# A change to a kernel

A Trainium2 kernel in raw Bass for eight cores. Each change is traced through the code before it is run; then its result is given, and at the end why.

## The inputs

From the reference program:

~~~python
D_MODEL = 1024
BATCH = 4
SEQ = 8192
DEPTH = 2
NORM_EPS = 1e-5
N_EVEN = (DEPTH + 1) // 2
N_ODD = DEPTH // 2
POOL_WINDOWS = (2, 4, 8, 16)
N_POOL_GROUPS = len(POOL_WINDOWS)
POOL_WIDTH = D_MODEL
POOL_GC = POOL_WIDTH // N_POOL_GROUPS
CONV_WIDTH = D_MODEL
CONV_K = 3
EVEN_WIDTH = POOL_WIDTH + CONV_WIDTH
EVEN_IN = POOL_WIDTH + 3 * CONV_WIDTH + EVEN_WIDTH
HEAD_DIM = 64
N_HEADS = D_MODEL // HEAD_DIM
N_KV_HEADS = 2
GROUP = N_HEADS // N_KV_HEADS
ATTN_WIDTH = N_HEADS * HEAD_DIM
KV_WIDTH = N_KV_HEADS * HEAD_DIM
ODD_IN = ATTN_WIDTH + 2 * KV_WIDTH + ATTN_WIDTH
WINDOW = 128
Q_BLOCK = 128
ROPE_THETA = 500000.0
ROT_DIMS = HEAD_DIM // 4
def setup_inputs(seed: int = 0) -> dict:
    key = jax.random.key(seed)
    ks = jax.random.split(key, 16)
    nrm = jax.random.normal
    f32 = jnp.float32
    x = nrm(ks[0], (BATCH, SEQ, D_MODEL), f32)
    positions = jnp.broadcast_to(jnp.arange(SEQ, dtype=jnp.int32), (BATCH, SEQ))
    norm_g = 1.0 + 0.02 * nrm(ks[1], (DEPTH, D_MODEL), f32)
    w_in_even = nrm(ks[2], (N_EVEN, D_MODEL, EVEN_IN), f32) * D_MODEL ** -0.5
    w_pool = nrm(ks[3], (N_EVEN, N_POOL_GROUPS, POOL_GC, POOL_GC), f32) * POOL_GC ** -0.5
    pool_scale = 1.0 + 0.02 * nrm(ks[4], (N_EVEN, POOL_WIDTH), f32)
    conv_w = nrm(ks[5], (N_EVEN, CONV_K, CONV_WIDTH), f32) * CONV_K ** -0.5
    w_out_even = nrm(ks[6], (N_EVEN, EVEN_WIDTH, D_MODEL), f32) * EVEN_WIDTH ** -0.5
    w_in_odd = nrm(ks[7], (N_ODD, D_MODEL, ODD_IN), f32) * D_MODEL ** -0.5
    b_in_odd = 0.02 * nrm(ks[8], (N_ODD, ODD_IN), f32)
    attn_sinks = nrm(ks[9], (N_ODD, N_HEADS), f32)
    w_out_odd = nrm(ks[10], (N_ODD, ATTN_WIDTH, D_MODEL), f32) * ATTN_WIDTH ** -0.5
    b_out_odd = 0.02 * nrm(ks[11], (N_ODD, D_MODEL), f32)
    final_norm_g = 1.0 + 0.02 * nrm(ks[12], (D_MODEL,), f32)
    return {"x": x, "positions": positions, "norm_g": norm_g,
            "w_in_even": w_in_even, "w_pool": w_pool, "pool_scale": pool_scale,
            "conv_w": conv_w, "w_out_even": w_out_even,
            "w_in_odd": w_in_odd, "b_in_odd": b_in_odd, "attn_sinks": attn_sinks,
            "w_out_odd": w_out_odd, "b_out_odd": b_out_odd,
            "final_norm_g": final_norm_g}
~~~

## The kernel

This version passes the check below. Parts that the changes do not touch are left out, as marked.

~~~python
from contextlib import ExitStack
import numpy as np
import concourse.bass as bass
import concourse.mybir as mybir
from concourse.bass_utils import run_bass_kernel_spmd
F32 = mybir.dt.float32
BF16 = mybir.dt.bfloat16
I32 = mybir.dt.int32
AF = mybir.ActivationFunctionType
ALU = mybir.AluOpType
AX = mybir.AxisListType
NCORES = 8
# ... lines 13 to 24 left out
TILE_BLOCKS = [list(range(4 * i, 4 * i + 4)) for i in range(7)] + [[28], [29, 30, 31, 32]]
# ... lines 26 to 29 left out
NT1 = 8
NB1 = 32
# ... lines 32 to 36 left out
C_BZ = 57
C_INVF = 65
C_NEG = 66
C_MHALF = 67
C_KV = 68
NCST = 70
R_BOUT = 0
R_FG = 1024
NROW = 2048
# ... lines 46 to 48 left out
W1_K, W1_V, W1_Q, W1_Z, W1_O = 0, 1, 2, 10, 18
class Signal:
# ... lines 51 to 58 left out
    def inc(self, key):
        self.n += self.step
        self.at[key] = self.n
        return self.sem, self.step
    def of(self, key):
# ... lines 64 to 75 stand in the diff
    + ["wl%d" % i for i in range(15)] + ["hs%d" % i for i in range(8)] + ["ys%d" % i for i in range(2)]
    + ["yl%d" % i for i in range(8)] + ["tq%d" % i for i in range(2)] + ["tk%d" % i for i in range(2)]
    + ["qd%d" % i for i in range(8)] + ["qr%d" % i for i in range(2)]
    + ["xk%d" % i for i in range(2)]
)
def layer0_steps():
    steps = []
    first = TILE_BLOCKS[0]
    for pair in (first[:2], first[2:], ["h"]):
        for what in ("n0s", "n0y", "n0T"):
            steps += [(what, 0, b) for b in pair]
    late = []
    for i, blocks in enumerate(TILE_BLOCKS):
# ... lines 89 to 97 left out
        rest = nxt[2:]
# ... lines 99 to 101 left out
        for st, b in enumerate(blocks):
# ... lines 103 to 107 left out
            if rest_T:
                steps.append(rest_T.pop(0))
            if st >= 2:
                steps.append(("n1T", i, blocks[st - 2]))
            if st >= 1:
                steps.append(("n1y", i, blocks[st - 1]))
        steps += rest_T
        late = [[("n1s", i, blocks[-1])] + ([("n1T", i, blocks[-2])] if len(blocks) > 1 else [])
                + [("n1y", i, blocks[-1])], [("n1T", i, blocks[-1])]]
        if not nxt:
            for part in late:
# ... lines 119 to 171 stand in the diff
            orders[eng].append((now + lag, no, (name, i, j)))
    return {eng: [step for _, _, step in sorted(steps)] for eng, steps in orders.items()}
def build():
    sig = {name: Signal() for name in COMPUTE}
    sig.update({name: Signal(16) for name in DMAS})
    bank_of = {}
    write_program(sig, bank_of)
    return write_program(sig, bank_of)
def custom_ap(ap, dims):
    return type(ap)(tensor=ap.tensor, offset=ap.offset, ap=dims)
def write_program(sig, bank_of):
    nc = bass.Bass("TRN2", target_bir_lowering=False)
    stack = ExitStack()
    for name, s in sig.items():
        s.bind(stack.enter_context(nc.semaphore("s_" + name)))
    mm = sig["mm"]
# ... lines 188 to 199 left out
    rowc_d = din("rowc", [128, NROW])
# ... lines 201 to 204 left out
    y1_d = nc.dram_tensor("y1d", [NB0, 128, 1024], BF16, kind="Internal").ap()
    q_d = nc.dram_tensor("qd", [2, 128, 8, 512], BF16, kind="Internal").ap()
    tab_d = nc.dram_tensor("tabd", [24, TL], F32, kind="Internal").ap()
    def sbuf(where, name, shape, dt):
        return where.enter_context(nc.sbuf_tensor(name, shape, dt))
# ... lines 210 to 216 stand in the diff
    frs = sbuf(stack, "frs", [128, 32], F32)
    a0 = ExitStack()
    we = sbuf(a0, "we", [128, 48, 1024], BF16)
# ... lines 220 to 226 left out
    SW = [sbuf(a0, "SW%d" % i, [128, 512], F32) for i in range(2)]
# ... lines 228 to 235 left out
    a1 = ExitStack()
    w1 = sbuf(a1, "w1", [128, 26, 1024], BF16)
    yL = sbuf(a1, "yL", [128, 2, 4, 8, 128], BF16)
    tq = sbuf(a1, "tq", [128, 2, 512], F32)
    tk = sbuf(a1, "tk", [32, 2, 512], F32)
    rt = sbuf(a1, "rt", [128, 4, 512], F32)
# ... lines 242 to 248 stand in the diff
    nm = sbuf(a1, "nm", [128, 2, 16], F32)
    dm = sbuf(a1, "dm", [128, 2, 16], F32)
    es = sbuf(a1, "es", [128, 2, 16], F32)
    mx = sbuf(a1, "mx", [128, 2, 4], F32)
    den = sbuf(a1, "den", [128, 4, 4], F32)
    P = sbuf(a1, "P", [128, 2, 2, 8, 128], BF16)
    PF = sbuf(a1, "PF", [128, 2, 8, 128], BF16)
    PU = sbuf(a1, "PU", [128, 2, 8, 128], BF16)
    PL = sbuf(a1, "PL", [128, 2, 8, 128], BF16)
# ... lines 258 to 266 stand in the diff
    a1.close()
    ps = stack.enter_context(nc.psum_tensor("ps", [128, 8, 512], F32))
    def col(i):
        return cst[:, i:i + 1]
    def we_chunk(kind, idx, part):
        if kind == "B":
            return we[:, 4 * idx + part, :]
        return we[:, 32 + 8 * part + idx, :]
# ... lines 275 to 280 left out
    order = [(s[0][1], s[2]) for s in l0 if s[0] in ("n0s", "n1s")]
    for no, who in enumerate(order):
# ... lines 283 to 290 left out
    def unit_free(i, k):
        no = unit_no(i, k) - 2
# ... lines 293 to 301 left out
    def layer0_done(e):
        for b in range(25, 33):
            e.wait_ge(*sig["hs%d" % (b % 8)].of(b))
        e.wait_ge(*sig["ys1"].of(31))
        e.wait_ge(*sig["ys0"].of(32))
        e.wait_ge(*sig["ybf"].of(("1", 32)))
        e.wait_ge(*sig["bmul"].of((LAST0, 7)))
        e.wait_ge(*sig["abig"].of(last_unit))
        e.wait_ge(*sig["wtail"].of(last_unit))
# ... lines 311 to 313 left out
    def _(e):
        e.dma_start(out=cst[:], in_=cst_d).then_inc(*sig["cstd"].inc(0))
        e.dma_start(out=SU[0][:, 0:264].bitcast(I32), in_=pos16).then_inc(*sig["posd"].inc(0))
        def load_x(b):
            if b != "h" and b >= 8:
                e.wait_ge(*sig["ybf"].of(("1", b - 8)))
                if b > 8:
                    e.wait_ge(*sig["hs%d" % (b % 8)].of(b - 8))
            if b == 7:
                e.wait_ge(*sig["ybf"].of(("0", "h")))
            e.dma_start(out=h[:, hslot[b], :], in_=x_ext[HIST + 128 * b:HIST + 128 * b + 128, :]).then_inc(
                *sig["x%d" % hslot[b]].inc(b))
        for b in TILE_BLOCKS[0]:
            load_x(b)
        e.dma_start(out=h[0:16, 7, :], in_=x_ext[0:16, :]).then_inc(*sig["xh"].inc(0))
# ... lines 329 to 334 stand in the diff
                e.wait_ge(*sig["resid"].of((0, b, 1)))
                e.dma_start(out=h1_d[128 * (b - 1):128 * b, :], in_=h[:, hslot[b], :]).then_inc(
                    *sig["hs%d" % hslot[b]].inc(b))
            if what == "n1T":
                e.wait_ge(*sig["y1d"].of(b))
                e.dma_start(out=y1_d[b], in_=y1s[:, b % 2, :]).then_inc(*sig["ys%d" % (b % 2)].inc(b))
            if (what, i, b) == ("unit",) + last_unit:
                e.wait_ge(*mm.of(("z",) + last_unit))
                e.dma_start(out=vec[:], in_=vec_d).then_inc(*sig["vecd"].inc(0))
# ... lines 344 to 346 left out
                for st in range(4):
                    e.wait_ge(*sig["ys%d" % ((1 + st) % 2)].of(1 + st))
                    e.dma_start(out=yL[:, 0, st, :, :].rearrange("p k t -> p (k t)"), in_=y1_d[1 + st]).then_inc(
# ... lines 350 to 382 left out
        for what, i, j in l1["SP"]:
# ... lines 384 to 426 left out
    def _(e):
# ... lines 428 to 447 left out
        def transposes(key, ends, src, banks):
            b = claim(banks, key, *ends)
            p = ps[:, b, :].bitcast(BF16)
            for kc in range(8):
                r = e.transpose(out=p[:, kc * 128:(kc + 1) * 128], in_=src[:, kc * 128:(kc + 1) * 128], identity=identb[:])
            r.then_inc(*mm.inc(key))
        e.wait_ge(*sig["ident"].of(0))
        for what, i, b in l0:
# ... lines 456 to 463 left out
            elif what in ("n0T", "n1T"):
                ly = what[1]
# ... lines 466 to 512 left out
            if what == "op":
                st = TILE_BLOCKS[i].index(b)
# ... lines 515 to 528 left out
        def proj1(key, w, src, n, ends):
            b = claim(proj_bank(), key, *ends)
            wk = w.rearrange("p (k n) -> p k n", k=8)
            for kc in range(8):
                r = e.matmul(out=ps[:, b, 0:n], lhsT=wk[:, kc, :], rhs=src(kc), start=kc == 0, stop=kc == 7)
            r.then_inc(*mm.inc(key))
        def y_tile(i):
            if i < 0:
                return lambda kc: yL[:, 1, 0, kc, :]
            return lambda kc: yL[:, i % 2, :, kc, :]
        arrived = set()
        for what, i, j in layer1_tensor_order():
            n = 128 if i < 0 else 512
            if what in "kqv" and i >= 0 and i not in arrived:
                arrived.add(i)
                for st in range(4):
                    e.wait_ge(*sig["yl%d" % (4 * (i % 2) + st)].of(4 * i + st))
            if what == "k":
                if i < 0:
                    e.wait_ge(*sig["wl2"].of("w1"))
                    e.wait_ge(*sig["yl4"].of(-1))
                proj1(("kl", i), w1[:, W1_K, :], y_tile(i), n, [("kcp", i)])
            if what == "q":
                if i == 0 and j in (0, 4):
                    e.wait_ge(*sig["wl%d" % (3 + j // 4)].of("w1"))
                proj1(("ql", i, j), w1[:, W1_Q + j, :], y_tile(i), n, [("rt", (i, j)) if j < 2 else ("qcp", (i, j))])
# ... lines 555 to 561 stand in the diff
                for st in range(1 if i < 0 else 4):
                    for kc in range(8):
                        lhs = yL[:, 1, 0, kc, :] if i < 0 else yL[:, i % 2, st, kc, :]
# ... lines 565 to 571 stand in the diff
                    e.wait_ge(*(sig["kcy"].of((t - 1, 0)) if t else sig["kad"].of(-1)))
                    e.wait_ge(*sig["kad"].of(t))
                pr = (4 * i + j) % 2
                b = claim([2 * pr, 2 * pr + 1], ("sc", i, j), ("pexp", (i, j)))
                for c2 in range(2):
# ... lines 577 to 587 stand in the diff
                    e.wait_ge(*sig["pu"].of((i, j // 2)))
                    e.wait_ge(*sig["pl"].of((i, j // 2)))
                if st == 0 and j == 0:
                    e.wait_ge(*sig["vd"].of(t))
                    e.wait_ge(*(sig["kcy"].of((t - 1, 1)) if t else sig["vd"].of(-1)))
                b = claim([5], ("pv", i, j), ("nrm", (i, j)))
                for c2 in range(2):
                    for kv in range(2):
                        hh = 4 * (j % 2) + 2 * c2 + kv
                        o = 128 * (2 * c2 + kv)
                        e.matmul(out=ps[:, b, o:o + 65], lhsT=PU[:, u, hh, :], rhs=vaug[:, t % 2, st, kv, :], start=True,
                                 stop=False)
# ... lines 600 to 605 stand in the diff
            if what == "op":
                if i == 0 and j == 0:
                    e.wait_ge(*sig["wl7"].of("w1"))
# ... lines 609 to 618 stand in the diff
        def act(out, in_, func, **kw):
            return e.activation(out=out, in_=in_, func=func, **kw)
        e.wait_ge(*sig["cstd"].of(0))
        e.wait_ge(*sig["ropd"].of("sin"))
        act(SU[0][:, 0:264], SW[0][:, 0:264], AF.Sin).then_inc(*sig["tsin"].inc("sin"))
        act(SU[1][:, 0:264], SW[0][:, 0:264], AF.Sin, scale=-1.0).then_inc(*sig["tsin"].inc("nsin"))
        e.wait_ge(*sig["ropd"].of("cos"))
        act(SW[1][:, 0:264], SZ[0][:, 0:264], AF.Sin).then_inc(*sig["tsin"].inc("cos"))
        e.wait_ge(*sig["tsin"].of("cos"))
# ... lines 628 to 630 left out
        for what, i, b in l0:
            if what in ("n0s", "n1s"):
                ly = what[1]
# ... lines 634 to 645 left out
            if what in ("n0y", "n1y"):
                ly = what[1]
# ... lines 648 to 651 left out
                act(ybuf[0:p, yslot[who], :], h[0:p, hslot[b], :], AF.Copy,
                    scale=rstd[0:p, int(ly), ncol(b):ncol(b) + 1]).then_inc(*sig["ybf"].inc(who))
            if what == "unit":
# ... lines 655 to 658 left out
                if i == 0:
# ... lines 660 to 669 left out
                    hb = bank_of[("hist",) + u]
# ... lines 671 to 683 left out
                else:
                    e.wait_ge(*mm.of(("hc",) + u))
                    e.copy(out=SZ[s][:, 0:n], in_=ps[:, bank_of[("hc",) + u], 0:n]).then_inc(*sig["hcp"].inc(u))
                    e.wait_ge(*sig["cu"].of(u))
                    act(SZ[s][:, 0:n], SU[s][:, 2:2 + n], AF.Copy, scale=col(C_CW + 16 + idx)).then_inc(*sig["v0s"].inc(u))
                    e.wait_ge(*mm.of(("zb",) + u))
                    act(SW[s][:, 0:n], ps[:, bank_of[("zb",) + u], 0:n], AF.Silu).then_inc(*sig["silg"].inc(u))
        for what, i, j in l1["ACT"]:
            n = 128 if i < 0 else 512
            if what == "kc":
                e.wait_ge(*mm.of(("kl", i)))
                if i >= 0:
                    e.wait_ge(*sig["kad"].of(i - 1))
                act(Kc[:, 0:n], ps[:, bank_of[("kl", i)], 0:n], AF.Identity, bias=col(C_BK)).then_inc(*sig["kcp"].inc(i))
            if what == "qc":
                e.wait_ge(*mm.of(("ql", i, j)))
                if i >= 1:
# ... lines 701 to 717 stand in the diff
                    e.wait_ge(*mm.of(("pt", i - 2, j // 2)))
                b = bank_of[("sc", i, j)]
                for c2 in range(2):
                    for kv in range(2):
                        hh = 4 * (j % 2) + 2 * c2 + kv
                        r = act(P[:, i % 2, j // 2, hh, :], ps[:, b + c2, 128 * kv:128 * kv + 128], AF.Exp, scale=0.125,
                                bias=nm[:, i % 2, 4 * j + 2 * c2 + kv:4 * j + 2 * c2 + kv + 1])
                r.then_inc(*sig["pexp"].inc((i, j)))
                if j == 3:
                    e.wait_ge(*sig["dm"].of(i))
                    if i >= 2:
# ... lines 729 to 736 stand in the diff
            if what == "fs":
                e.wait_ge(*sig["resid"].of((1, i, 1)))
                if i >= 1:
# ... lines 740 to 749 stand in the diff
            return e.tensor_tensor(out=out, in0=a, in1=b, op=op)
        def stt(out, a, s, b, op0, op1):
# ... lines 752 to 759 stand in the diff
        def mark(ins, key=None):
            step[0] += 1
            k = key or step[0]
            ins.then_inc(*sig["ropd"].inc(k))
            e.wait_ge(*sig["ropd"].of(k))
        posi = SU[0][:, 0:264].bitcast(I32)
        ki = SU[1][:, 0:264].bitcast(I32)
        ang, tmp, cs = SZ[0][:, 0:264], SZ[1][:, 0:264], SW[0][:, 0:264]
# ... lines 768 to 780 left out
        for what, i, b in l0:
            if what in ("n0T", "n1T"):
                ly = what[1]
# ... lines 784 to 802 left out
            if what == "unit":
# ... lines 804 to 853 left out
                else:
# ... lines 855 to 858 left out
                    e.wait_ge(*sig["cu"].of(u))
                    e.wait_ge(*sig["v0s"].of(u))
                    e.wait_ge(*sig["chead"].of(u))
                    stt(SZ[s][:, 0:n], SU[s][:, 1:1 + n], col(C_CW + 8 + idx), SZ[s][:, 0:n], ALU.mult, ALU.add).then_inc(
                        *sig["v1"].inc(u))
                    e.wait_ge(*sig["v1"].of(u))
                    stt(SZ[s][:, 0:n], SU[s][:, 0:n], col(C_CW + idx), SZ[s][:, 0:n], ALU.mult, ALU.add).then_inc(
                        *sig["v2"].inc(u))
                    e.wait_ge(*sig["silg"].of(u))
                    e.wait_ge(*mm.of(("gb",) + u))
                    tt(SW[s][:, 0:n], ps[:, bank_of[("gb",) + u], 0:n], SW[s][:, 0:n], ALU.mult).then_inc(*sig["gz"].inc(u))
            if what == "op":
                for nh in range(2):
                    e.wait_ge(*mm.of(("op", 0, b, nh)))
                    e.wait_ge(*sig["ybf"].of(("0", b)))
                    hv = h[:, hslot[b], 512 * nh:512 * nh + 512]
# ... lines 875 to 882 stand in the diff
        e.wait_ge(*sig["init1"].of("ns"))
        for what, i, j in l1["DVE"]:
            if what == "rt":
                ba = bank_of[("ql", i, j)]
# ... lines 887 to 892 left out
                stt(rt[:, 2 * j, :], ps[:, ba, :], col(C_BQ + j), tq[:, j, :], ALU.add, ALU.mult).then_inc(
                    *sig["rt"].inc((i, j, 0)))
                stt(rt[:, 2 * j + 1, :], ps[:, ba, :], col(C_BQ + j), tq[:, 1 - j, :], ALU.add, ALU.mult).then_inc(
                    *sig["rt"].inc((i, j)))
            if what == "kd":
                nb = 1 if i < 0 else 4
                e.wait_ge(*sig["kr"].of(i))
                if i >= 2:
                    e.wait_ge(*mm.of(("sc", 4 * (i - 2) + 3, 3)))
                    e.wait_ge(*sig["kcy"].of((i - 2, 0)))
                for kv in range(2):
                    dst = Kbd[:, 0, 0:1, kv, :] if i < 0 else Kbd[:, i % 2, 1:5, kv, :]
                    e.tensor_scalar(out=dst, in0=Kc[:, 0:128 * nb].rearrange("p (b t) -> p b t", b=nb),
                                    scalar1=col(C_KV + kv), scalar2=None, op0=ALU.mult).then_inc(
                        *sig["kad"].inc(i if kv else (i, "half")))
            if what == "vd":
# ... lines 909 to 912 left out
                else:
                    if i >= 2:
                        e.wait_ge(*mm.of(("pv", 4 * (i - 2) + 3, 3)))
                        e.wait_ge(*sig["kcy"].of((i - 2, 1)))
                    dst = vaug[:, i % 2, 1:5, :, 0:64]
# ... lines 918 to 982 stand in the diff
    def _(e):
        def load(no, key, dst, src):
            e.dma_start(out=dst, in_=src).then_inc(*sig["wl%d" % no].inc(key))
        def four(t, lo):
            return t[:, lo:lo + 4, :].rearrange("p c n -> p (c n)")
        def load0(no):
            if no < 8:
                load(no, 0, four(we, 4 * no), wB[no])
            elif no < 10:
                load(no, 0, four(we, 32 + 4 * (no - 8)), wut[no - 8])
            elif no == 10:
                load(no, 0, y1s[:, :, :].rearrange("p a b -> p (a b)"), wpl)
            elif no < 13:
                load(no, 0, four(we, 40 + 4 * (no - 11)), wzA[no - 11])
# ... lines 997 to 1016 stand in the diff
                ly = what[1]
                p = 16 if b == "h" else 128
                c = ncol(b)
                e.wait_ge(*sig["sq"].of((ly, b)))
                r = rstd[0:p, int(ly), c:c + 1]
                e.tensor_scalar(out=r, in0=ss[0:p, int(ly), c:c + 1], scalar1=EPS, scalar2=None, op0=ALU.add).then_inc(
                    *sig["rs0"].inc((ly, b)))
# ... lines 1024 to 1029 stand in the diff
                n = 128 * nblk(i)
                s = unit_no(i, b) % 2
                if i == 0:
                    while nload[0] < 17 and nload[0] < 4 + 2 * b:
                        load0(nload[0])
# ... lines 1035 to 1037 left out
                if i == 0 and b < 2:
                    for g in range(3):
                        e.wait_ge(*sig["tb%d" % g].of(0))
                if kind == "A":
                    e.wait_ge(*(sig["utail"].of((i - 1, b)) if i else sig["uhist"].of(u)))
                    e.tensor_copy(out=SU[s][:, 0:16], in_=ucar[:, idx, :]).then_inc(*sig["uhead"].inc(u))
                    e.wait_ge(*sig["uhead"].of(u))
                    e.wait_ge(*sig["ucp"].of(u))
# ... lines 1046 to 1069 left out
        for what, i, j in l1["POOL"]:
            if what == "kr":
# ... lines 1072 to 1079 left out
                e.tensor_tensor(out=XP[:, 0:n], in0=XP[:, 0:n], in1=tk[:, 1, 0:n], op=ALU.mult).then_inc(*sig["kb"].inc(i))
                e.wait_ge(*sig["kb"].of(i))
                e.tensor_tensor(out=kr, in0=kr, in1=XP[:, 0:n], op=ALU.add).then_inc(*sig["kr"].inc(i))
            if what == "kcy" and 0 <= i < NT1 - 1:
                e.wait_ge(*sig["kad"].of(i))
                e.wait_ge(*sig["vd"].of(i))
                if i >= 1:
                    e.wait_ge(*mm.of(("sc", 4 * (i - 1), 3)))
                    e.wait_ge(*mm.of(("pv", 4 * (i - 1), 3)))
# ... lines 1089 to 1091 left out
            if what == "qa":
                e.wait_ge(*sig["rt"].of((i, 1)))
                for p in range(2):
                    if i >= 1:
                        e.wait_ge(*sig["qd%d" % p].of(i - 1))
# ... lines 1097 to 1138 stand in the diff
    sub = w[:, cols]
    return np.ascontiguousarray(sub.reshape(8, 128, len(cols)).transpose(1, 0, 2).reshape(128, 8 * len(cols)))
def prepare(inputs):
# ... lines 1142 to 1170 left out
    cst = np.zeros((128, NCST), f)
# ... lines 1172 to 1183 left out
    rowc = np.zeros((128, NROW), f)
# ... lines 1185 to 1227 left out
~~~

## The check

Each version is built for the chip and then run in the instruction-level simulator with its race detector on. The run must end, and the outputs must be finite and agree with the reference within bounds. A version can fail by a data race, a semaphore race, a deadlock, NaN or inf, wrong values, a read of memory that it has not written, or a refusal by the build. The simulator fills memory that was never written with NaN and refuses most reads of bytes that still belong to an earlier tile.

## Change 1, to the kernel above

~~~diff
--- before.py
+++ after.py
@@ -64,12 +64,12 @@
         return self.sem, self.at.get(key, 1)
 COMPUTE = (
     "mm",
-    "sq", "ybf", "foldS", "uhist", "hhist", "ucp", "silz", "hcp", "v0s", "silg", "tsin", "kcp", "qcp", "zb", "th", "pexp",
-    "es", "pf", "fsq", "fsc",
-    "ident", "masku", "ropd", "foldV", "whist", "chist", "yTd", "y1d", "scan", "pcor", "pool", "abig", "cu", "v1", "v2",
-    "gz", "resid", "init1", "hbz", "neg", "cmb", "mx", "nm", "dm", "pu", "den", "rcp", "nrm", "gate", "rt", "vd", "kad",
+    "sq", "ybf", "foldS", "uhist", "hhist", "ucp", "silz", "hcp", "v0s", "silg", "tsin", "kcp", "qcp", "zs", "pexp",
+    "es", "pf", "fsq",
+    "ident", "ropd", "foldV", "whist", "chist", "yTd", "y1d", "scan", "pcor", "pool", "abig", "cu", "v1", "v2",
+    "gz", "resid", "init1", "neg", "cmb", "mx", "nm", "dm", "den", "rcp", "nrm", "gate", "rt", "vd", "kad",
     "idf", "mtri", "rs0", "rs", "uhead", "utail", "wtail", "chead", "ctail", "bmul", "ka", "kb", "kr", "kcy", "qad",
-    "pl", "bias", "zm", "zg", "fin",
+    "pu", "pl", "bout", "fsc", "fin",
 )
 DMAS = (
     ["cstd", "pcd", "rowd", "vecd", "posd", "xh"] + ["tb%d" % i for i in range(3)] + ["x%d" % i for i in range(8)]
@@ -119,53 +119,62 @@
                 steps += part
     return steps
 def layer1_tensor_order():
-    fill = [("z", 0, c) for c in range(4, 8)]
-    for i in range(1, NT1):
-        fill += [("k", i, 0), ("q", i, 0), ("q", i, 1), ("v", i, 0)]
-        fill += [("q", i, j) for j in range(2, 8)] + [("z", i, c) for c in range(8)]
     order = [("k", -1, 0), ("v", -1, 0)] + [("q", 0, j) for j in range(6)] + [("k", 0, 0), ("v", 0, 0)]
-    order += [("q", 0, j) for j in range(6, 8)] + [("z", 0, c) for c in range(4)]
-    for n in range(NB1 + 2):
-        a, b, c = (m if 0 <= m < NB1 else None for m in (n, n - 1, n - 2))
-        period = [("sc", a, 0), ("fa", c, 0), ("fill", 0, 0), ("pt", b, 0), ("fill", 0, 0), ("sc", a, 1), ("op", c, 0),
-                  ("pt", b, 1), ("fill", 0, 0), ("pv", b, 0), ("sc", a, 2), ("op", c, 1), ("pv", b, 1), ("fill", 0, 0),
-                  ("sc", a, 3), ("pv", b, 2)] + [("fill", 0, 0)] * (n % 4 < 2) + [("pv", b, 3)]
+    order += [("q", 0, j) for j in range(6, 8)] + [("z", 0, c) for c in range(8)]
+    for n in range(NB1 + 3):
+        t = n // 4 + 1
+        if t >= NT1:
+            fill = []
+        elif n % 2:
+            fill = [("z", t, 2 * (n % 4 - 1) + c) for c in range(4)]
+        else:
+            fill = [("q", t, j) for j in range(3, 8)] if n % 4 else [("k", t, 0), ("q", t, 0), ("q", t, 1), ("v", t, 0),
+                                                                  ("q", t, 2)]
+        b, c, d = n - 1, n - 2, n - 3
+        if n % 2:
+            period = [("sv", n, 0), ("pt", b, 0), ("op", d, 1), ("sv", n, 1), ("fill", 0, 0), ("fa", c, 0), ("fill", 0, 0),
+                      ("pt", b, 1), ("fill", 0, 0), ("fill", 0, 0), ("sv", n, 2), ("op", c, 0), ("sv", n, 3)]
+        else:
+            period = [("sv", n, 0), ("pt", b, 0), ("op", d, 1), ("fill", 0, 0), ("sv", n, 1), ("fill", 0, 0), ("fa", c, 0),
+                      ("fill", 0, 0), ("sv", n, 2), ("pt", b, 1), ("fill", 0, 0), ("sv", n, 3), ("op", c, 0), ("fill", 0, 0)]
         for what, m, j in period:
             if what == "fill":
                 order += [fill.pop(0)] if fill else []
-            elif m is not None:
+            elif what == "sv" or 0 <= m < NB1:
                 order.append((what, m, j))
     return order
-STEP_US = {"sc": 0.45, "pt": 0.5, "pv": 0.25, "fa": 0.5, "op": 1.75, "k": 1.75, "q": 1.75, "z": 1.75, "v": 1.85}
+def values_of(n, j):
+    m, y = (n - 2, j + 2) if j < 2 else (n - 1, j - 2)
+    return (m, y) if 0 <= m < NB1 else None
+STEP_US = {"sv": 0.75, "pt": 0.5, "fa": 0.5, "op": 1.95, "k": 1.75, "q": 1.75, "z": 1.75, "v": 1.85}
 AFTER = {
     "k": [("ACT", "kc", 0.1), ("SP", "kx", 0.8), ("POOL", "kr", 3.0), ("DVE", "kd", 8.0)],
     "q": [("DVE", "rt", 0.1), ("ACT", "qc", 0.1), ("POOL", "qa", 1.7), ("SP", "qd", 1.5)],
     "v": [("DVE", "vd", 0.1)],
-    "z": [("ACT", "zt", 0.1), ("POOL", "zm", 1.6)],
-    "sc": [("DVE", "cm", 0.1), ("ACT", "ex", 2.0), ("POOL", "hb", 0.1)],
-    "pt": [("DVE", "pu", 0.1), ("ACT", "pf", 1.0), ("POOL", "pl", 2.2)],
-    "pv": [("DVE", "nr", 0.1)],
+    "z": [("ACT", "zs", 0.1)],
+    "sv": [("DVE", "sv", 0.1), ("ACT", "ex", 2.9)],
+    "pt": [("ACT", "pf", 0.1), ("POOL", "pl", 1.3)],
     "fa": [("DVE", "ga", 0.1)],
-    "op": [("DVE", "rs", 0.1), ("ACT", "fs", 1.0), ("POOL", "fr", 2.4), ("ACT", "fn", 6.0), ("POOL", "ff", 7.2),
-           ("SP", "st", 10.0), ("SP", "hl", 14.0)],
+    "op": [("DVE", "rs", 0.1), ("ACT", "fs", 1.0), ("POOL", "ff", 2.6), ("SP", "st", 6.8), ("SP", "hl", 10.0)],
 }
 def layer1_orders():
     orders = {"ACT": [], "DVE": [], "POOL": [], "SP": []}
     now = 0.0
     for no, (what, i, j) in enumerate(layer1_tensor_order()):
-        if what == "sc" and j == 0:
+        if what == "sv" and j == 0 and i < NB1:
             if i % 4 == 0:
                 orders["SP"].append((now, no, ("tab", i // 4 + 1, 0)))
             if i % 4 == 1:
                 orders["POOL"].append((now, no, ("kcy", i // 4, 0)))
                 orders["SP"].append((now, no, ("yl", i // 4 + 2, 0)))
             if i == 0:
+                orders["POOL"].append((now, no, ("bo", 0, 0)))
                 orders["SP"].append((now, no, ("hl", -1, 0)))
         now += STEP_US[what]
         for eng, name, lag in AFTER[what]:
-            if name in ("hb",) and j:
+            if j == 0 and name in ("fs", "ff", "st", "hl"):
                 continue
-            if j == 0 and name in ("fs", "fr", "fn", "ff", "st", "hl"):
+            if name == "ex" and i >= NB1:
                 continue
             if name == "rt" and j >= 2 or name == "qc" and j < 2 or name == "qa" and j != 1 or name == "qd" and j == 0:
                 continue
@@ -210,7 +219,6 @@
     cst = sbuf(stack, "cstt", [128, NCST], F32)
     identb = sbuf(stack, "identb", [128, 128], BF16)
     msk = sbuf(stack, "msk", [128, 128], F32)
-    masku = sbuf(stack, "masku", [128, 128], BF16)
     ss = sbuf(stack, "ss", [128, 2, NB0 + 1], F32)
     rstd = sbuf(stack, "rstd", [128, 2, NB0 + 1], F32)
     fss = sbuf(stack, "fss", [128, 32], F32)
@@ -242,7 +250,6 @@
     qs = sbuf(a1, "qs", [128, 8, 512], BF16)
     Kc = sbuf(a1, "Kc", [128, 512], F32)
     vec = sbuf(a1, "vect", [128, NVEC], F32)
-    hbz = sbuf(a1, "hbz", [128, 8], F32)
     Kbd = sbuf(a1, "Kbd", [128, 2, 5, 2, 128], BF16)
     XP = sbuf(a1, "XP", [32, 512], F32)
     vaug = sbuf(a1, "vaug", [128, 2, 5, 2, 65], BF16)
@@ -258,9 +265,10 @@
     qT = sbuf(a1, "qT", [128, 2, 8, 512], BF16)
     attn = sbuf(a1, "attn", [128, 2, 1024], BF16)
     junk = sbuf(a1, "junk", [128, 1024], BF16)
-    zb = sbuf(a1, "zb", [128, 2, 512], F32)
-    th = sbuf(a1, "th", [128, 2, 512], F32)
-    zg = sbuf(a1, "zg", [128, 2, 8, 512], BF16)
+    zg = sbuf(a1, "zg", [128, 3, 8, 512], BF16)
+    bo = sbuf(a1, "bo", [128, 1024], BF16)
+    bparts = sbuf(a1, "bparts", [128, 3, 1024], BF16)
+    ones = sbuf(a1, "ones", [128, 128], BF16)
     ag = sbuf(a1, "ag", [128, 3, 8, 128], BF16)
     h1 = sbuf(a1, "h1", [128, 5, 1024], F32)
     rowc = sbuf(a1, "rowct", [128, NROW], F32)
@@ -329,6 +337,8 @@
         e.dma_start(out=pcorr[:], in_=pcorr_d).then_inc(*sig["pcd"].inc(0))
         for what, i, b in l0:
             if what == "unit" and b == 3 and i + 1 < NT0:
+                if i == 0:
+                    e.wait_ge(*mm.of(("gb", 0, 3)))
                 for nb in TILE_BLOCKS[i + 1]:
                     load_x(nb)
             if what == "n1y" and b >= 1:
@@ -555,7 +565,7 @@
             if what == "z":
                 if i == 0 and j in (0, 4):
                     e.wait_ge(*sig["wl%d" % (5 + j // 4)].of("w1"))
-                proj1(("zl", i, j), w1[:, W1_Z + j, :], y_tile(i), n, [("th", (i, j))])
+                proj1(("zl", i, j), w1[:, W1_Z + j, :], y_tile(i), n, [("zs", (i, j))])
             if what == "v":
                 b = claim(proj_bank(), ("vl", i), ("vd", i))
                 wv = w1[:, W1_V, :].rearrange("p (k n) -> p k n", k=8)
@@ -565,7 +575,7 @@
                         r = e.matmul(out=ps[:, b, 128 * st:128 * st + 128], lhsT=lhs, rhs=wv[:, kc, :], start=kc == 0,
                                      stop=kc == 7)
                 r.then_inc(*mm.inc(("vl", i)))
-            if what == "sc":
+            if what == "sv" and i < NB1:
                 t, st = divmod(i, 4)
                 if st == 0 and j == 0:
                     e.wait_ge(*sig["qr%d" % (t % 2)].of(t))
@@ -577,11 +587,8 @@
                     r = e.matmul(out=ps[:, b + c2, :], lhsT=qT[:, t % 2, 2 * j + c2, 128 * st:128 * st + 128],
                                  rhs=Kbd[:, t % 2, st:st + 2, :, :].rearrange("p a b t -> p (a b t)"), start=True, stop=True)
                 r.then_inc(*mm.inc(("sc", i, j)))
-            if what == "pt":
-                e.wait_ge(*sig["pexp"].of((i, 2 * j + 1)))
-                transposes(("pt", i, j), [("pu", (i, j)), ("pf", (i, j))],
-                           P[:, i % 2, j, :, :].rearrange("p h t -> p (h t)"), [4])
-            if what == "pv":
+            if what == "sv" and values_of(i, j):
+                i, j = values_of(i, j)
                 t, st = divmod(i, 4)
                 u = j // 2
                 if j % 2 == 0:
@@ -600,6 +607,10 @@
                         r = e.matmul(out=ps[:, b, o:o + 65], lhsT=PL[:, u, hh, :], rhs=vaug[:, t % 2, st + 1, kv, :],
                                      start=False, stop=True)
                 r.then_inc(*mm.inc(("pv", i, j)))
+            if what == "pt":
+                e.wait_ge(*sig["pexp"].of((i, 2 * j + 1)))
+                transposes(("pt", i, j), [("pf", (i, j))],
+                           P[:, i % 2, j, :, :].rearrange("p h t -> p (h t)"), [4])
             if what == "fa":
                 e.wait_ge(*sig["nrm"].of((i, 3)))
                 transposes(("aT", i), [("gate", i)], attn[:, i % 2, :], [5])
@@ -609,10 +620,14 @@
                     e.wait_ge(*sig["wl8"].of("w1"))
                 if j == 0:
                     e.wait_ge(*sig["gate"].of(i))
+                    if i == 0:
+                        for part in range(3):
+                            e.wait_ge(*sig["bout"].of(("row", part)))
                 b = claim(proj_bank(), ("op", 1, i, j), ("resid", (1, i, j)))
+                e.matmul(out=ps[:, b, :], lhsT=ones[0:65, :], rhs=bo[0:65, 512 * j:512 * j + 512], start=True, stop=False)
                 for kc in range(8):
                     r = e.matmul(out=ps[:, b, :], lhsT=ag[:, i % 3, kc, :], rhs=w1[:, W1_O + kc, 512 * j:512 * j + 512],
-                                 start=kc == 0, stop=kc == 7)
+                                 start=False, stop=kc == 7)
                 r.then_inc(*mm.inc(("op", 1, i, j)))
     @block.scalar
     def _(e):
@@ -701,17 +716,14 @@
                     e.wait_ge(*sig["qd%d" % j].of(i - 1))
                 act(qs[:, j, :], ps[:, bank_of[("ql", i, j)], :], AF.Identity, bias=col(C_BQ + j)).then_inc(
                     *sig["qcp"].inc((i, j)))
-            if what == "zt":
-                s = (8 * i + j) % 2
+            if what == "zs":
                 if i == 0 and j == 0:
                     layer0_done(e)
-                    e.wait_ge(*sig["hbz"].of(0))
-                if i or j >= 2:
-                    e.wait_ge(*sig["zg"].of((i, j - 2) if j >= 2 else (i - 1, j + 6)))
+                if i >= 3 and j == 0:
+                    e.wait_ge(*sig["gate"].of(4 * (i - 3) + 3))
                 e.wait_ge(*mm.of(("zl", i, j)))
-                z = ps[:, bank_of[("zl", i, j)], :]
-                act(zb[:, s, :], z, AF.Identity, scale=0.5, bias=hbz[:, j:j + 1]).then_inc(*sig["zb"].inc((i, j)))
-                act(th[:, s, :], z, AF.Tanh, scale=0.5, bias=hbz[:, j:j + 1]).then_inc(*sig["th"].inc((i, j)))
+                act(zg[:, i % 3, j, :], ps[:, bank_of[("zl", i, j)], :], AF.Silu, bias=col(C_BZ + j)).then_inc(
+                    *sig["zs"].inc((i, j)))
             if what == "ex":
                 e.wait_ge(*sig["nm"].of((i, j)))
                 if i >= 2 and j % 2 == 0:
@@ -729,8 +741,9 @@
                         e.wait_ge(*sig["den"].of((i - 2, 3)))
                     act(es[:, i % 2, :], dm[:, i % 2, :], AF.Exp).then_inc(*sig["es"].inc(i))
             if what == "pf":
-                e.wait_ge(*sig["pu"].of((i, j)))
+                e.wait_ge(*mm.of(("pt", i, j)))
                 if i >= 1:
+                    e.wait_ge(*sig["pu"].of((i - 1, j)))
                     e.wait_ge(*sig["pl"].of((i - 1, j)))
                 e.copy(out=PF[:, j, :, :].rearrange("p h t -> p (h t)"),
                        in_=ps[:, bank_of[("pt", i, j)], :].bitcast(BF16)).then_inc(*sig["pf"].inc((i, j)))
@@ -740,10 +753,6 @@
                     e.wait_ge(*sig["fsq"].of(i - 1))
                 act(junk[:], h1[:, i % 5, :], AF.Square, scale=1.0 / 32, accum_out=fss[:, i:i + 1]).then_inc(
                     *sig["fsq"].inc(i))
-            if what == "fn":
-                e.wait_ge(*sig["rs"].of(("f", i)))
-                hv = h1[:, i % 5, :]
-                act(hv, hv, AF.Copy, scale=frs[:, i:i + 1]).then_inc(*sig["fsc"].inc(i))
     @block.vector
     def _(e):
         def tt(out, a, b, op):
@@ -752,8 +761,7 @@
             return e.scalar_tensor_tensor(out=out, in0=a, scalar=s, in1=b, op0=op0, op1=op1)
         e.wait_ge(*sig["idf"].of(1))
         e.tensor_copy(out=identb[:], in_=SW[1][:, 0:128]).then_inc(*sig["ident"].inc(0))
-        e.wait_ge(*sig["mtri"].of(0))
-        e.tensor_copy(out=masku[:], in_=SW[1][:, 128:256]).then_inc(*sig["masku"].inc(0))
+        e.wait_ge(*sig["mtri"].of("msk"))
         e.wait_ge(*sig["cstd"].of(0))
         e.wait_ge(*sig["posd"].of(0))
         step = [0]
@@ -875,8 +883,6 @@
                     tt(hv, ps[:, bank_of[("op", 0, b, nh)], :], hv, ALU.add).then_inc(*sig["resid"].inc((0, b, nh)))
         e.wait_ge(*mm.of(("op", 0, 32, 1)))
         e.memset(vaug[:, :, :, :, 64:65], 1.0).then_inc(*sig["init1"].inc("vo"))
-        e.tensor_scalar(out=hbz[:], in0=cst[:, C_BZ:C_BZ + 8], scalar1=0.5, scalar2=None, op0=ALU.mult).then_inc(
-            *sig["hbz"].inc(0))
         nsink = vec[:, V_NSINK:V_NSINK + 16]
         e.wait_ge(*sig["vecd"].of(0))
         e.tensor_scalar(out=nsink, in0=nsink, scalar1=-1.0, scalar2=None, op0=ALU.mult).then_inc(*sig["init1"].inc("ns"))
@@ -918,65 +924,65 @@
                 tt(dst, ps[:, bank_of[("vl", i)], 0:128 * nb].rearrange("p (b k d) -> p b k d", b=nb, k=2),
                    vec[:, V_BV:V_BV + 128].rearrange("p (k d) -> p k d", k=2).unsqueeze(1).to_broadcast([128, nb, 2, 64]),
                    ALU.add).then_inc(*sig["vd"].inc(i))
-            if what == "cm":
-                b = bank_of[("sc", i, j)]
-                pair = ps[:, b:b + 2, :].rearrange("p c (a k t) -> p c a k t", a=2, k=2)
-                old, new = pair[:, :, 0, :, :], pair[:, :, 1, :, :]
-                e.wait_ge(*mm.of(("sc", i, j)))
-                if i == 0:
-                    e.tensor_scalar(out=old, in0=old, scalar1=col(C_NEG), scalar2=None, op0=ALU.add).then_inc(
-                        *sig["neg"].inc(j))
-                    e.wait_ge(*sig["neg"].of(j))
-                e.copy_predicated(out=old, mask=msk[:].bitcast(I32).unsqueeze(1).unsqueeze(1).to_broadcast([128, 2, 2, 128]),
-                                  data=new).then_inc(*sig["cmb"].inc((i, j)))
-                e.wait_ge(*sig["cmb"].of((i, j)))
-                e.tensor_reduce(out=mx[:, j % 2, :], in_=old, axis=AX.X, op=ALU.max).then_inc(*sig["mx"].inc((i, j)))
-                e.wait_ge(*sig["mx"].of((i, j)))
-                if i >= 2 and j == 0:
-                    e.wait_ge(*sig["es"].of(i - 2))
-                stt(nm[:, i % 2, 4 * j:4 * j + 4], mx[:, j % 2, :], -0.125, nsink[:, 4 * j:4 * j + 4],
-                    ALU.mult, ALU.min).then_inc(*sig["nm"].inc((i, j)))
-                if j == 3:
+            if what == "sv":
+                val = values_of(i, j)
+                if i < NB1:
+                    b = bank_of[("sc", i, j)]
+                    pair = ps[:, b:b + 2, :].rearrange("p c (a k t) -> p c a k t", a=2, k=2)
+                    old, new = pair[:, :, 0, :, :], pair[:, :, 1, :, :]
+                    e.wait_ge(*mm.of(("sc", i, j)))
+                    if i == 0:
+                        e.tensor_scalar(out=old, in0=old, scalar1=col(C_NEG), scalar2=None, op0=ALU.add).then_inc(
+                            *sig["neg"].inc(j))
+                        e.wait_ge(*sig["neg"].of(j))
+                    e.copy_predicated(out=old, mask=msk[:].bitcast(I32).unsqueeze(1).unsqueeze(1).to_broadcast(
+                        [128, 2, 2, 128]), data=new).then_inc(*sig["cmb"].inc((i, j)))
+                if val:
+                    m, y = val
+                    pv = ps[:, bank_of[("pv",) + val], :].rearrange("p (h d) -> p h d", h=4)
+                    sm = den[:, y, :]
+                    if y == 0:
+                        e.wait_ge(*sig["es"].of(m))
+                    e.wait_ge(*mm.of(("pv",) + val))
+                    if m:
+                        e.wait_ge(*sig["nrm"].of((m - 1, y)))
+                    tt(sm.unsqueeze(2), pv[:, :, 64:65], es[:, m % 2, 4 * y:4 * y + 4].unsqueeze(2), ALU.add).then_inc(
+                        *sig["den"].inc(val))
+                if i < NB1:
+                    e.wait_ge(*sig["cmb"].of((i, j)))
+                    e.tensor_reduce(out=mx[:, j % 2, :], in_=old, axis=AX.X, op=ALU.max).then_inc(*sig["mx"].inc((i, j)))
+                if val:
+                    e.wait_ge(*sig["den"].of(val))
+                    e.reciprocal(out=sm, in_=sm).then_inc(*sig["rcp"].inc(val))
+                if i < NB1:
+                    e.wait_ge(*sig["mx"].of((i, j)))
+                    if i >= 2 and j == 0:
+                        e.wait_ge(*sig["es"].of(i - 2))
+                    stt(nm[:, i % 2, 4 * j:4 * j + 4], mx[:, j % 2, :], -0.125, nsink[:, 4 * j:4 * j + 4],
+                        ALU.mult, ALU.min).then_inc(*sig["nm"].inc((i, j)))
+                if val:
+                    e.wait_ge(*sig["rcp"].of(val))
+                    if val == (0, 0):
+                        layer0_done(e)
+                    if m >= 2 and y == 0:
+                        e.wait_ge(*mm.of(("aT", m - 2)))
+                    tt(attn[:, m % 2, 256 * y:256 * y + 256].rearrange("p (h d) -> p h d", h=4), pv[:, :, 0:64],
+                       sm.unsqueeze(2).to_broadcast([128, 4, 64]), ALU.mult).then_inc(*sig["nrm"].inc(val))
+                if i < NB1 and j == 3:
                     e.wait_ge(*sig["nm"].of((i, 3)))
                     tt(dm[:, i % 2, :], nm[:, i % 2, :], nsink, ALU.subtract).then_inc(*sig["dm"].inc(i))
-            if what == "pu":
-                e.wait_ge(*mm.of(("pt", i, j)))
-                if i >= 1:
-                    e.wait_ge(*mm.of(("pv", i - 1, 2 * j + 1)))
-                tt(PU[:, j, :, :], ps[:, bank_of[("pt", i, j)], :].bitcast(BF16).rearrange("p (h t) -> p h t", h=8),
-                   masku[:].unsqueeze(1).to_broadcast([128, 8, 128]), ALU.mult).then_inc(*sig["pu"].inc((i, j)))
-            if what == "nr":
-                pv = ps[:, bank_of[("pv", i, j)], :].rearrange("p (h d) -> p h d", h=4)
-                k = (i, j)
-                if j == 0:
-                    e.wait_ge(*sig["es"].of(i))
-                e.wait_ge(*mm.of(("pv",) + k))
-                sm = den[:, j, :]
-                if i:
-                    e.wait_ge(*sig["nrm"].of((i - 1, j)))
-                tt(sm.unsqueeze(2), pv[:, :, 64:65], es[:, i % 2, 4 * j:4 * j + 4].unsqueeze(2), ALU.add).then_inc(
-                    *sig["den"].inc(k))
-                e.wait_ge(*sig["den"].of(k))
-                e.reciprocal(out=sm, in_=sm).then_inc(*sig["rcp"].inc(k))
-                e.wait_ge(*sig["rcp"].of(k))
-                if i == 0 and j == 0:
-                    e.wait_ge(*sig["zb"].of((0, 0)))
-                if i >= 2 and j == 0:
-                    e.wait_ge(*mm.of(("aT", i - 2)))
-                tt(attn[:, i % 2, 256 * j:256 * j + 256].rearrange("p (h d) -> p h d", h=4), pv[:, :, 0:64],
-                   sm.unsqueeze(2).to_broadcast([128, 4, 64]), ALU.mult).then_inc(*sig["nrm"].inc(k))
             if what == "ga":
                 t, st = divmod(i, 4)
                 e.wait_ge(*mm.of(("aT", i)))
-                e.wait_ge(*sig["zg"].of((t, 7)))
+                e.wait_ge(*sig["zs"].of((t, 7)))
                 if i >= 3:
                     e.wait_ge(*mm.of(("op", 1, i - 3, 1)))
                 tt(ag[:, i % 3, :, :], ps[:, bank_of[("aT", i)], :].bitcast(BF16).rearrange("p (k t) -> p k t", k=8),
-                   zg[:, t % 2, :, 128 * st:128 * st + 128], ALU.mult).then_inc(*sig["gate"].inc(i))
+                   zg[:, t % 3, :, 128 * st:128 * st + 128], ALU.mult).then_inc(*sig["gate"].inc(i))
             if what == "rs":
                 e.wait_ge(*mm.of(("op", 1, i, j)))
                 if j == 0:
-                    e.wait_ge(*sig["bias"].of(i))
+                    e.wait_ge(*sig["x%d" % (i % 5)].of(("1", i)))
                 hv = h1[:, i % 5, 512 * j:512 * j + 512]
                 tt(hv, ps[:, bank_of[("op", 1, i, j)], :], hv, ALU.add).then_inc(*sig["resid"].inc((1, i, j)))
     @block.gpsimd
@@ -997,20 +1003,18 @@
             elif no < 17:
                 q = (2, 3, 0, 1)[no - 13]
                 load((13, 14, 0, 1)[q], "wo%d" % q, four(wo, 4 * q), woe[q])
-        load0(0)
-        load0(1)
         e.wait_ge(*sig["cstd"].of(0))
         e.memset(SW[1][:, 0:128], 0.0).then_inc(*sig["idf"].inc(0))
         e.wait_ge(*sig["idf"].of(0))
         e.affine_select(out=SW[1][:, 0:128], in_=SW[1][:, 0:128], pattern=[[-1, 128]], compare_op=ALU.not_equal, fill=1.0,
                         base=0, channel_multiplier=1).then_inc(*sig["idf"].inc(1))
         e.memset(msk[:], 1.0).then_inc(*sig["mtri"].inc("one"))
-        e.memset(SW[1][:, 128:256], 1.0).then_inc(*sig["mtri"].inc("ones"))
-        e.wait_ge(*sig["mtri"].of("ones"))
+        e.wait_ge(*sig["mtri"].of("one"))
         e.affine_select(out=msk[:], in_=msk[:], pattern=[[-1, 128]], compare_op=ALU.is_ge, fill=0.0, base=0,
                         channel_multiplier=1).then_inc(*sig["mtri"].inc("msk"))
-        e.affine_select(out=SW[1][:, 128:256], in_=SW[1][:, 128:256], pattern=[[-1, 128]], compare_op=ALU.is_gt, fill=0.0,
-                        base=0, channel_multiplier=1).then_inc(*sig["mtri"].inc(0))
+        e.wait_ge(*sig["x0"].of(0))
+        e.wait_ge(*sig["x1"].of(1))
+        load0(0)
         nload = [2]
         for what, i, b in l0:
             if what in ("n0s", "n1s"):
@@ -1024,6 +1028,8 @@
                 e.wait_ge(*sig["rs0"].of((ly, b)))
                 e.tensor_tensor(out=r, in0=r, in1=cst[0:p, C_MHALF:C_MHALF + 1], op=ALU.pow).then_inc(
                     *sig["rs"].inc((ly, b)))
+                if ly == "0" and b == 3:
+                    load0(1)
             if what == "unit":
                 kind, idx = UNITS[b]
                 u = (i, b)
@@ -1097,42 +1103,44 @@
                     a, c = ((0, 2), (3, 1))[p]
                     e.tensor_tensor(out=qs[:, p, :], in0=rt[:, a, :], in1=rt[:, c, :],
                                     op=(ALU.subtract, ALU.add)[p]).then_inc(*sig["qad"].inc((i, p)))
-            if what == "zm":
-                s = (8 * i + j) % 2
-                if i == 0 and j == 0:
-                    layer0_done(e)
-                    e.dma_start(out=rowc[:], in_=rowc_d).then_inc(*sig["rowd"].inc(0))
-                if i >= 2 and j == 0:
-                    e.wait_ge(*sig["gate"].of(4 * (i - 2) + 3))
-                e.wait_ge(*sig["zb"].of((i, j)))
-                e.wait_ge(*sig["th"].of((i, j)))
-                e.tensor_tensor(out=th[:, s, :], in0=th[:, s, :], in1=zb[:, s, :], op=ALU.mult).then_inc(
-                    *sig["zm"].inc((i, j)))
-                e.wait_ge(*sig["zm"].of((i, j)))
-                e.tensor_tensor(out=zg[:, i % 2, j, :], in0=th[:, s, :], in1=zb[:, s, :], op=ALU.add).then_inc(
-                    *sig["zg"].inc((i, j)))
-            if what == "hb":
-                e.wait_ge(*sig["x%d" % (i % 5)].of(("1", i)))
+            if what == "bo":
+                layer0_done(e)
+                e.dma_start(out=rowc[:], in_=rowc_d).then_inc(*sig["rowd"].inc(0))
+                e.memset(bo[:], 0.0).then_inc(*sig["bout"].inc("zero"))
+                e.memset(ones[:], 1.0).then_inc(*sig["bout"].inc("ones"))
+                e.wait_ge(*sig["bout"].of("ones"))
                 e.wait_ge(*sig["rowd"].of(0))
-                e.tensor_tensor(out=h1[:, i % 5, :], in0=h1[:, i % 5, :], in1=rowc[:, R_BOUT:R_BOUT + 1024],
-                                op=ALU.add).then_inc(*sig["bias"].inc(i))
+                rest = rowc[:, R_BOUT:R_BOUT + 1024]
+                for part in range(3):
+                    if part:
+                        e.tensor_tensor(out=rest, in0=rest, in1=bparts[:, part - 1, :], op=ALU.subtract).then_inc(
+                            *sig["bout"].inc(("rest", part)))
+                        e.wait_ge(*sig["bout"].of(("rest", part)))
+                    e.tensor_copy(out=bparts[:, part, :], in_=rest).then_inc(*sig["bout"].inc(("part", part)))
+                    e.wait_ge(*sig["bout"].of(("part", part)))
+                    r = 32 * part
+                    e.tensor_copy(out=bo[r:r + 1, :], in_=bparts[r:r + 1, part, :]).then_inc(*sig["bout"].inc(("row", part)))
             if what == "pl":
                 e.wait_ge(*sig["pf"].of((i, j)))
                 if i >= 1:
                     e.wait_ge(*mm.of(("pv", i - 1, 2 * j + 1)))
+                e.affine_select(out=PU[:, j, :, :], in_=PF[:, j, :, :], pattern=[[0, 8], [-1, 128]], compare_op=ALU.is_gt,
+                                fill=0.0, base=0, channel_multiplier=1).then_inc(*sig["pu"].inc((i, j)))
                 e.affine_select(out=PL[:, j, :, :], in_=PF[:, j, :, :], pattern=[[0, 8], [1, 128]], compare_op=ALU.is_ge,
                                 fill=0.0, base=0, channel_multiplier=-1).then_inc(*sig["pl"].inc((i, j)))
-            if what == "fr":
+            if what == "ff":
                 e.wait_ge(*sig["fsq"].of(i))
                 e.tensor_scalar(out=frs[:, i:i + 1], in0=fss[:, i:i + 1], scalar1=EPS, scalar2=None, op0=ALU.add).then_inc(
                     *sig["rs0"].inc(("f", i)))
                 e.wait_ge(*sig["rs0"].of(("f", i)))
                 e.tensor_tensor(out=frs[:, i:i + 1], in0=frs[:, i:i + 1], in1=col(C_MHALF), op=ALU.pow).then_inc(
                     *sig["rs"].inc(("f", i)))
-            if what == "ff":
+                e.wait_ge(*sig["rs"].of(("f", i)))
+                hv = h1[:, i % 5, :]
+                e.tensor_scalar(out=hv, in0=hv, scalar1=frs[:, i:i + 1], scalar2=None, op0=ALU.mult).then_inc(
+                    *sig["fsc"].inc(i))
                 e.wait_ge(*sig["fsc"].of(i))
-                e.tensor_tensor(out=h1[:, i % 5, :], in0=h1[:, i % 5, :], in1=rowc[:, R_FG:R_FG + 1024], op=ALU.mult).then_inc(
-                    *sig["fin"].inc(i))
+                e.tensor_tensor(out=hv, in0=hv, in1=rowc[:, R_FG:R_FG + 1024], op=ALU.mult).then_inc(*sig["fin"].inc(i))
     stack.close()
     return nc
 def _blk(w, cols):
~~~

### Trace

1. Hunks in order.
   - Semaphore names: drops `masku`, `hbz`, `zb`, `th`, `zm`, `zg`, `bias`; adds `zs`, `bout`; moves `pu` and `fsc`.
   - `layer1_tensor_order`: `sc` and `pv` merge into `sv`. `values_of` delays the values: slots 0 and 1 take block n-2 parts 2 and 3, slots 2 and 3 take block n-1 parts 0 and 1. The fills are tied to n.
   - SBUF: `masku`, `hbz`, `zb`, `th` go. `zg` grows from two slots to three; `bo`, `bparts`, `ones` arrive.
   - SP: a wait on `gb` before the tile-1 x loads.
   - PE: `sv`, `pt` ended by `pf` alone, and a bias matmul in `op`.
   - ACT: one Silu into `zg`, and `fn` removed. DVE: interleaved `sv`.
   - Pool: `load0` timing, `msk`, `bo`, PU by `affine_select`, and `ff` with the scaling.

2. Startup. Pool issues `mtri` "one" (1), waits for it, then "msk" (2). DVE waits for "msk", and `SW[1][:, 128:256]` loses its only printed use. `load0(0)` waits on x0 and x1, which SP issues unconditionally. `load0(1)` runs in the n0s step of block 3, before `nload = [2]` continues in the units. Whether unit 3 has a `gb` key lies in left-out lines.

3. Bias operands. `bo` is zeroed (bout 1) and `ones` set (2), and the wait for 2 covers both memsets. Rows 0, 32 and 64 receive three bf16 parts, each after a wait on its part. PE waits for all three rows at block 0. The contraction over 65 partitions with ones adds the three parts into every output row; the other rows are zero. The start moves to this matmul, so the weight matmuls use `start=False` on the same bank. `rowc` is loaded after `layer0_done` and waited for through `rowd`. The writers are in place.

4. PU and PL. Both selects wait for `pf` and for pv of the previous block. PE waits for both `pu` and `pl` before reading. PF is rewritten after `pu` and `pl` of block i-1. GPSIMD reads SBUF PF rather than PSUM, so the operand is legal. This closes.

5. `zg` with three slots: the write for tile i waits at j 0 for `gate` of block 4(i-3)+3, the last reader of that slot. The gate reads slot t%3 after `zs` (t,7). This closes too.

6. Does layer 1 still fit? The `a1` allocations are all printed, except for the value of NVEC. In bytes per partition:
   - w1 53248, yL 16384, tq 4096, tk 4096, rt 8192: 86016.
   - qs 8192, Kc 2048: 96256. vec has at least 16 + 128 floats, 576: 96832.
   - Kbd 5120, XP 2048, vaug 2600: 106600. nm, dm, es 384, mx 32, den 64: 107080.
   - P 8192, PF, PU, PL 12288: 127560. qT 16384, attn 4096, junk 2048: 150088.
   - zg 24576, bo 2048, bparts 6144, ones 256: 183112.
   - ag 6144, h1 20480, rowc 8192: 217928.
   
   The outer stack adds cst 280, identb 256, msk 512, ss 264, rstd 264, fss 128, frs 128: 1832. Total 219760.

7. The limit: the Trainium skill on SBUF gives 224 KiB active per partition, less a 16 KiB DMA descriptor scratch, about 208 KiB usable, which is 212992. The old version: 217928 - 8448 + 32 = 209512 for `a1` (old zg, zb and th together also take 24576), with stack 2088, so 211600. That fits with 1392 to spare. The new version exceeds the limit by 6768. Narrow tiles such as `tk` and `XP` still reserve their bytes on all partitions, so they cannot lower the sum. `rowc`, allocated last, ends past the usable range.

8. Does the new order also run? Take `vd` for tile 2. DVE has `if i >= 2: e.wait_ge(*mm.of(("pv", 4 * (i - 2) + 3, 3)))`, thus pv (3,3). In the new order period n = 4 fills tile t = 2 with k, q0, q1, v, q2. Its even period places the fourth fill, v, after sv(4,2) and pt, before sv(4,3). But (3,3) is `values_of(5, 1)`, one period later.

9. Can PE reach sv(5,1) while DVE stands at `vd` 2? pv (3,1) at sv(4,3) needs nrm (3,0), made by DVE in sv(4,2), so it goes on. pv (3,2) at sv(5,0) takes bank 5 after pv (3,1), whose end is nrm (3,1). That comes from DVE sv(4,3), sorted behind `vd` (both lags are 0.1, and v is earlier). The wait in `claim` is in left-out lines, but its arguments name that end. PE waits for DVE, and DVE waits for pv (3,3). This is a cycle.

10. The old order, as a check: six, six, four and four fills a period put v of tile 2 as the last fill of n = 4, directly before pv (3,3), whose bank needs only nrm (3,2), already ahead of `vd` on DVE. So the old code passes and the delayed values break it.

11. Remaining places. The tail runs to n = 34: values (31,2) and (31,3) at n = 33, op (31,1) at n = 34. The `es` slot for n is written after den (n-2,3), and `attn` waits on aT m-2. In `ff`, `fsc` precedes `fin`, and each is waited for. No other fault shows.

12. Weighing: two faults stand, the space overrun of 6768 bytes and the cycle at `vd` 2. Both are fixed by the code rather than by timing. Allocation comes first, when the program is built, so the forecast is that the build refuses the kernel for lack of SBUF. The deadlock would follow if the allocator offered the scratch as well.

Verdict before the run: the build refuses it (chance of passing: 3 in 100).

### Result

The version was refused by the build.

~~~text
AssertionError: ran out of SBUF while allocating tensor rowct (dt.float32[128, 2048]); need 8192B, have 1184B (base=228160, top=229344)
  line 1228, in kernel: _CACHE["nc"] = build()
  line 187, in build: write_program(sig, bank_of)
  line 274, in write_program: rowc = sbuf(a1, "rowct", [128, NROW], F32)
  line 218, in sbuf: return where.enter_context(nc.sbuf_tensor(name, shape, dt))
~~~

## Trying a fix

The build stops at `rowct`: it needs 8192 B per partition and 1184 B remain between base 228160 and top 229344, so 7008 B are short. Step 7 named this fault. The hunk's new `zg` equals the old `zg`, `zb` and `th` together; `bo` 2048, `bparts` 6144 and `ones` 256, less `masku` 256 and `hbz` 32, add 8160. A repair needs 7008 B without losing the bias matmul. `bparts` can use the third `zg` slot, first written by tile 2, and `bo` the bias half of `rowc`, dead once the parts exist: 8192 B. Steps 8 and 9 also found the `vd` 2 cycle: `v` of tile t precedes slot (4t-3, 1), which holds its pv. As first fill after that slot it is in time, exchanged with `z` 0.

~~~diff
--- before.py
+++ after.py
@@ -128,6 +128,8 @@
         elif n % 2:
             fill = [("z", t, 2 * (n % 4 - 1) + c) for c in range(4)]
+            if n % 4 == 1:
+                fill[0] = ("v", t, 0)
         else:
-            fill = [("q", t, j) for j in range(3, 8)] if n % 4 else [("k", t, 0), ("q", t, 0), ("q", t, 1), ("v", t, 0),
+            fill = [("q", t, j) for j in range(3, 8)] if n % 4 else [("k", t, 0), ("q", t, 0), ("q", t, 1), ("z", t, 0),
                                                                   ("q", t, 2)]
         b, c, d = n - 1, n - 2, n - 3
@@ -267,10 +269,10 @@
     junk = sbuf(a1, "junk", [128, 1024], BF16)
     zg = sbuf(a1, "zg", [128, 3, 8, 512], BF16)
-    bo = sbuf(a1, "bo", [128, 1024], BF16)
-    bparts = sbuf(a1, "bparts", [128, 3, 1024], BF16)
-    ones = sbuf(a1, "ones", [128, 128], BF16)
+    bparts = zg[:, 2, 0:6, :].rearrange("p (a b) n -> p a (b n)", b=2)
     ag = sbuf(a1, "ag", [128, 3, 8, 128], BF16)
     h1 = sbuf(a1, "h1", [128, 5, 1024], F32)
     rowc = sbuf(a1, "rowct", [128, NROW], F32)
+    bo = rowc[:, R_BOUT:R_BOUT + 512].bitcast(BF16)
+    ones = sbuf(a1, "ones", [128, 128], BF16)
     a1.close()
     ps = stack.enter_context(nc.psum_tensor("ps", [128, 8, 512], F32))
@@ -720,4 +722,6 @@
                 if i == 0 and j == 0:
                     layer0_done(e)
+                if i == 2 and j == 0:
+                    e.wait_ge(*sig["bout"].of(("row", 2)))
                 if i >= 3 and j == 0:
                     e.wait_ge(*sig["gate"].of(4 * (i - 3) + 3))
@@ -1107,5 +1111,4 @@
                 layer0_done(e)
                 e.dma_start(out=rowc[:], in_=rowc_d).then_inc(*sig["rowd"].inc(0))
-                e.memset(bo[:], 0.0).then_inc(*sig["bout"].inc("zero"))
                 e.memset(ones[:], 1.0).then_inc(*sig["bout"].inc("ones"))
                 e.wait_ge(*sig["bout"].of("ones"))
@@ -1119,4 +1122,7 @@
                     e.tensor_copy(out=bparts[:, part, :], in_=rest).then_inc(*sig["bout"].inc(("part", part)))
                     e.wait_ge(*sig["bout"].of(("part", part)))
+                e.memset(bo, 0.0).then_inc(*sig["bout"].inc("zero"))
+                e.wait_ge(*sig["bout"].of("zero"))
+                for part in range(3):
                     r = 32 * part
                     e.tensor_copy(out=bo[r:r + 1, :], in_=bparts[r:r + 1, part, :]).then_inc(*sig["bout"].inc(("row", part)))
~~~

`rowct` should end at 228160 and `ones` at 228416, leaving 928 B. The new wait for the last bias row keeps ACT off slot 2 until its readers finish, and `bo` is cleared only after the last read of `rest`. `vd` follows its pv on both PE and DVE. The risks are the two views, bank claims and layer-0 waits in left-out lines, and a further fault hidden by the build error; the printed queues otherwise close. Chance of passing: 77 in 100.

The patched version deadlocked.

~~~text
DeadlockException: Deadlock detected!
simulate(): machine quiescent with 5 timeline(s) still parked — deadlock:
  Core 0: ACT waits for PE, PE waits for ACT.
  Core 0: ACT is stuck at I-13646 (EventSemaphore, just before kernel.py:752): s_mm (Sem100) is 638 and must be >= 641. PE I-7406 (Matmult, kernel.py:589) would add 1, but comes 3 instructions after I-7403, where PE is stuck; 520 more instructions would add to it.
  Core 0: PE is stuck at I-7403 (EventSemaphore, just before kernel.py:589): s_pexp (Sem115) is 6 and must be >= 7. ACT I-13654 (Activation, kernel.py:637) would add 1, but comes 8 instructions after I-13646, where ACT is stuck; 121 more instructions would add to it.
[cut]
~~~

### A second try, on top of the first

The first fault is gone: the build and the `vd` part of the run pass, and another cycle that the build error hid now shows. PE needs `s_pexp` 7, the exponentials of (1, 2), which `claim` takes as the end of the bank pair that sc (2, 0) reuses. ACT needs `s_mm` 641 from 638: sc (2, 0), pv (0, 2) and pt (1, 0) add three, so it likely stands at `pf` (1, 0). `layer1_orders` placed that first: after slot (1, 2) come 0.75, 0.75 and 0.5, since no op exists yet, so `pf` sorts at 2.1 and `ex` at 2.9. The changed `ex` lag set this off. A repair needs `ex` before any ACT step behind the second next slot. A lag below 2.1 gives this everywhere, start and tail included, without touching the PE order.

~~~diff
--- before.py
+++ after.py
@@ -155,5 +155,5 @@
     "v": [("DVE", "vd", 0.1)],
     "z": [("ACT", "zs", 0.1)],
-    "sv": [("DVE", "sv", 0.1), ("ACT", "ex", 2.9)],
+    "sv": [("DVE", "sv", 0.1), ("ACT", "ex", 1.9)],
     "pt": [("ACT", "pf", 0.1), ("POOL", "pl", 1.3)],
     "fa": [("DVE", "ga", 0.1)],
~~~

Two slots and the shortest step that feeds ACT always put the next `pf` at 2.1 or later, so `ex` at 1.9 precedes it. An earlier `ex` waits only for `nm` (and at j 3 `dm`) of its own slot and for older steps, and should form no new cycle. Space is unchanged. What remains is a race or wrong value not yet reached, in the aliased bias buffers, or a cycle through left-out lines on SP and Pool. Chance of passing: 76 in 100.

The patched version passed the check.

The first run ended in period 2, before tile 2's `v`, so "the `vd` part of the run pass" is false, as is "the printed queues otherwise close". The forecast "`rowct` should end at 228160 and `ones` at 228416, leaving 928 B" is false too: base 228160 already counted `bo`, `bparts` and `ones`, 8448 bytes together, so by that base `rowct` ends at 227904 and `ones` at 228160, which leaves 1184 bytes. The second run passes. The runs show that the space hunks clear the build and that the `ex` line alone parts the deadlock from the pass; no run tests the `v` order without its hunk, and the patched version was not run on a chip. The patch cures the faults. It gives up free use of `zg` slot 2: tile 2's first `zs` waits for `bout`. Reordering the PE steps at n = 2 is another place.

## Why change 1 failed

The space rule is the allocator's limit, stated by the message. It sits 32 bytes under the 224 KiB that the Trainium skill's SBUF page gives; the 16 KiB scratch is likely counted in the base. In `a1` the older kernel kept 1152 bytes of slack, which protected it.

The second rule is about order. An engine takes its list in turn, so a result that PE waits for must stand ahead of every step that waits for a later PE step. In the old order the steps before `pt` and the `pf` lag of 1.0 kept `pf` behind `ex`. In the new order `pf` (1, 0) stands 2.1 behind slot (1, 2), so the old lag of 2.0 would still have put `ex` first, and the raise to 2.9 put it behind.

On a chip. The build refuses this version, so no program exists and nothing reaches a chip.

The trace in hindsight. The forecast was right. Steps 6 and 7 decided it by the byte sum.

Step 2 "loses its only printed use" is false: the kernel still writes `SW[1][:, 0:264]` in the `tsin` step, which covers those columns; only the mask use goes.

Step 7 "exceeds the limit by 6768" is false, and so is the same number in step 12: the message gives 7008. Its "1392 to spare" is false too: 1152. Step 6 "ss 264, rstd 264" is false as well: `y1_d[b]` runs to block 32, so NB0 is at least 33 and each of the two takes at least 272 bytes.

Step 10 "six, six, four and four fills" is false: `[("fill", 0, 0)] * (n % 4 < 2)` adds one, so five, five, four, four. "the last fill of n = 4" is also false: v of tile 2 is the third fill of n = 5, still after pv (3,3), so the older order holds. Its "the delayed values break it" is incomplete: the change also moved v of tile 2 from n = 5 into n = 4.

Step 11 "No other fault shows" and step 12 "two faults stand" are false: the first try's run shows a cycle of `pf` and `ex` at n = 2, which the failing version has too and would meet before tile 2.

The cycle at `vd` 2 in steps 8 and 9 follows from the printed order but rests on the left-out body of `claim`; no run reached it unpatched. The patched version lacks it: v of tile 2 is the first fill of n = 5, after `sv` (5,1).

To carry over. When a change adds or enlarges SBUF tiles, add up every live SBUF allocation in bytes per partition, with the 16 KiB descriptor scratch, against the allocator's limit, here 32 bytes under 224 KiB, and keep a few hundred bytes to spare, since the message's base here lies somewhat above such a sum. When a change reorders periods or lags, sort each engine's list for the first periods, where steps are still absent, and look for a cycle there.
